# A change to a kernel

A Trainium2 kernel in Tile. Each change is traced through the code before it is run; then its result is given, and at the end why.

## The inputs

From the reference program:

~~~python
D_MODEL = 2048
BATCH = 1
SEQ = 256
DEPTH = 1
CHUNK = 64
D_MIX = D_MODEL
D_MLSTM = D_MIX // 2
MLSTM_HEADS = 4
MLSTM_HEAD_DIM = D_MLSTM // MLSTM_HEADS
D_RGLRU = D_MIX - D_MLSTM
RG_BLOCKS = 8
RG_BLOCK_DIM = D_RGLRU // RG_BLOCKS
CONV_WIDTH = 4
RG_C = 8.0
D_FF = 5632
FFN_WEIGHT = 0.5
ALPHA = float((2 * DEPTH) ** 0.25)
BETA = float((8 * DEPTH) ** -0.25)
LN_EPS = 1e-5
N_SUBLAYERS = 3
IN_COLS = 4 * D_MLSTM + 2 * MLSTM_HEADS + 2 * D_RGLRU
kernel_name = "hybrid_mlstm_rglru_macaron_block"
_drawn_inputs = setup_inputs
def setup_inputs(seed: int = 0) -> dict:
    key = jax.random.key(seed)
    ks = jax.random.split(key, 24)
    nrm = jax.random.normal
    f32 = jnp.float32
    x = nrm(ks[0], (BATCH, SEQ, D_MODEL), f32)
    c = nrm(ks[1], (BATCH, D_MODEL), f32)
    w_ada = nrm(ks[2], (DEPTH, D_MODEL, N_SUBLAYERS * 3 * D_MODEL), f32) * D_MODEL ** -0.5
    b_ada = 0.01 * nrm(ks[3], (DEPTH, N_SUBLAYERS * 3 * D_MODEL), f32)
    ffn1_w13 = nrm(ks[4], (DEPTH, D_MODEL, 2 * D_FF), f32) * D_MODEL ** -0.5
    ffn1_w2 = nrm(ks[5], (DEPTH, D_FF, D_MODEL), f32) * (D_FF ** -0.5 * BETA)
    w_in = nrm(ks[6], (DEPTH, D_MODEL, IN_COLS), f32) * D_MODEL ** -0.5
    f_start = 4 * D_MLSTM + MLSTM_HEADS
    b_in = 0.01 * nrm(ks[7], (DEPTH, IN_COLS), f32)
    b_in = b_in.at[:, f_start:f_start + MLSTM_HEADS].add(
        jnp.linspace(3.0, 6.0, MLSTM_HEADS, dtype=f32))
    mlstm_norm_g = 1.0 + 0.02 * nrm(ks[8], (DEPTH, MLSTM_HEADS, MLSTM_HEAD_DIM), f32)
    rg_conv_w = nrm(ks[9], (DEPTH, CONV_WIDTH, D_RGLRU), f32) * CONV_WIDTH ** -0.5
    rg_conv_b = 0.01 * nrm(ks[10], (DEPTH, D_RGLRU), f32)
    rg_wa = nrm(ks[11], (DEPTH, RG_BLOCKS, RG_BLOCK_DIM, RG_BLOCK_DIM), f32) * RG_BLOCK_DIM ** -0.5
    rg_ba = 0.01 * nrm(ks[12], (DEPTH, D_RGLRU), f32)
    rg_wx = nrm(ks[13], (DEPTH, RG_BLOCKS, RG_BLOCK_DIM, RG_BLOCK_DIM), f32) * RG_BLOCK_DIM ** -0.5
    rg_bx = 0.01 * nrm(ks[14], (DEPTH, D_RGLRU), f32)
    a_pow = jax.random.uniform(ks[15], (DEPTH, D_RGLRU), f32, 0.9, 0.999)
    p = a_pow ** (1.0 / RG_C)
    rg_lambda = jnp.log(p) - jnp.log1p(-p)
    w_out = nrm(ks[16], (DEPTH, D_MIX, D_MODEL), f32) * (D_MIX ** -0.5 * BETA)
    ffn2_w13 = nrm(ks[17], (DEPTH, D_MODEL, 2 * D_FF), f32) * D_MODEL ** -0.5
    ffn2_w2 = nrm(ks[18], (DEPTH, D_FF, D_MODEL), f32) * (D_FF ** -0.5 * BETA)
    ln_g = 1.0 + 0.02 * nrm(ks[19], (DEPTH, N_SUBLAYERS, D_MODEL), f32)
    ln_b = 0.01 * nrm(ks[20], (DEPTH, N_SUBLAYERS, D_MODEL), f32)
    return {"x": x, "c": c, "w_ada": w_ada, "b_ada": b_ada,
            "ffn1_w13": ffn1_w13, "ffn1_w2": ffn1_w2,
            "w_in": w_in, "b_in": b_in, "mlstm_norm_g": mlstm_norm_g,
            "rg_conv_w": rg_conv_w, "rg_conv_b": rg_conv_b,
            "rg_wa": rg_wa, "rg_ba": rg_ba, "rg_wx": rg_wx, "rg_bx": rg_bx,
            "rg_lambda": rg_lambda, "w_out": w_out,
            "ffn2_w13": ffn2_w13, "ffn2_w2": ffn2_w2,
            "ln_g": ln_g, "ln_b": ln_b}
def setup_inputs(seed=0):
    import zlib
    import numpy as np
    out = dict(_drawn_inputs(seed))
    spreads = {}
    factors = {'b_ada': 4.294,
     'mlstm_norm_g': 8.0,
     'rg_conv_b': 8.0,
     'rg_ba': 8.0,
     'rg_bx': 8.0,
     'ln_b': 2.912}
    for name, (base, spread) in spreads.items():
        noise = np.random.default_rng([zlib.crc32(name.encode()), seed]).standard_normal(out[name].shape)
        drawn = base * np.exp(spread * noise) if base else spread * noise
        out[name] = __import__('jax').numpy.asarray(drawn.astype(out[name].dtype))
    for name, factor in factors.items():
        out[name] = (out[name] * factor).astype(out[name].dtype)
    return out
~~~

## The kernel

This version passes the check below. Parts that the changes do not touch are left out, as marked.

~~~python
from contextlib import ExitStack, contextmanager
from itertools import chain
import numpy as np
import concourse.bass as bass
import concourse.tile as tile
from concourse import mybir
from concourse._compat import with_exitstack
from concourse.masks import make_identity
F32 = mybir.dt.float32
F32R = mybir.dt.float32r
AF = mybir.ActivationFunctionType
ALU = mybir.AluOpType
P = 128
D = 2048
S = 256
KT = D // P
NT = S // P
DFF = 5632
NFF = DFF // P
H = 4
DH = 256
CW = 4
RG_C = 8.0
ALPHA = float(2.0 ** 0.25)
EPS = 1e-5
GRP = 8
STAGES = (3, 4, 4, 5)
RAMP = 24
KEPT = 3
EARLY = ((0, 0), (0, 1), (1, 0), (1, 1))
# ... lines 31 to 38 stand in the diff
    cst = ctx.enter_context(tc.tile_pool(name="cst", bufs=1))
    big = ctx.enter_context(tc.tile_pool(name="big", bufs=1))
    wp = ctx.enter_context(tc.tile_pool(name="wp", bufs=1))
    psp = ctx.enter_context(tc.tile_pool(name="psp", bufs=8, space=bass.MemoryType.PSUM))
    sm = ctx.enter_context(tc.tile_pool(name="sm", bufs=4))
    ph = ctx.enter_context(tc.tile_pool(name="ph", bufs=1))
    def slot(name, dtype=F32):
        return ph.tile([P, SLOT], dtype, tag="slot", bufs=6, name=name)
    def spare():
        return [slot(w, F32R)[:, 0:2048] for w in ("sh", "sl")]
    def bank(name):
        return psp.tile([P, 512], F32, tag="ps", name=name)
    wide = [False]
    n_raw = [1]
    def raw_tile(name):
        n_raw[0] += wide[0]
        if wide[0] and n_raw[0] % 3 == 0:
            return slot(name)[:, 0:D]
# ... lines 57 to 65 stand in the diff
        raw, name, into = tile
        hi, lo = into() if into else [wp.tile([P, 2048], F32R, tag=w, bufs=3, name=w[0] + name) for w in ("hi", "lo")]
        step = 512 if fine[0] else 2048
        cols = [slice(c, c + step) for c in range(0, 2048, step)]
        for w in cols:
            act.copy(cut(hi, w), like(raw[:, w], hi))
        for w in cols:
            low.tensor_sub(cut(lo, w), like(raw[:, w], lo), cut(hi, w).bitcast(F32))
        return hi, lo
    def load_w(src, name, into=None):
        return split(load(src, name, into), nc.scalar, nc.vector)
    def cut(t, w):
        return t[:, w] if len(t.shape) == 2 else t[:, w.start // P:w.stop // P, :]
    def like(ap, t):
        return ap if len(t.shape) == 2 else ap.rearrange("p (a b) -> p a b", b=P)
    class Pinned:
        def __init__(self, engine):
            self.engine = engine
            self.last = None
        def __getattr__(self, op):
            def issue(*args, **kw):
                self.last = getattr(self.engine, op)(*args, **kw)
                tc.keep_in_program_order(self.last)
                return self.last
            return issue
    V, A, G, T, Q = (Pinned(e) for e in (nc.vector, nc.scalar, nc.gpsimd, nc.tensor, nc.sync))
# ... lines 92 to 94 left out
    def behind():
        with ExitStack() as stack:
            for e in (V, A, G):
                stack.enter_context(tc.issue_after(e.last.ins))
            yield
    ident = cst.tile([P, P], F32, name="ident")
    make_identity(nc, ident)
    mhalf = cst.tile([P, 1], F32, name="mhalf")
    nc.gpsimd.memset(mhalf, -0.5)
    def rows_of(ps, col):
        for k in range(4):
            T.matmul(ps[:, k * P:(k + 1) * P], col[:, k:k + 1].to_broadcast([P, P]), ident, start=True, stop=True)
# ... lines 107 to 113 stand in the diff
    c_rows = [bank(f"pc{n}") for n in range(4)]
# ... lines 115 to 128 stand in the diff
        raw = raw_tile(f"ada{i}") if raw is None else raw
        base = badac[:, s, j, kt:kt + 1]
        cs = [slice(n * D // parts, (n + 1) * D // parts) for n in range(parts)]
        for c in cs:
            queue().dma_start(raw[:, c], a["w_ada"][i][:, c])
        for n, c in enumerate(cs):
            to = adac[:, s, j, kt:kt + 1] if n == parts - 1 else sc[:, n:n + 1]
            vec.tensor_tensor_reduce(raw[:, c], raw[:, c], scb[:, c], 1.0, base, ALU.mult, ALU.add, to)
            base = to
    def ada_until(s, j, kt):
        while any(key == (s, j, kt) for _, key in todo):
            ada_tile(V if wide[0] else nc.vector)
    def tick():
        credit[0] += credit[1]
        while todo and credit[0] >= 1.0:
            credit[0] -= 1.0
            ada_tile(V if wide[0] else nc.vector)
    def gate_rows(s, weight):
        ps = bank(f"adag{s}")
        nc.tensor.transpose(ps[0:KT, 0:P], adac[:, s, 2, :], ident)
# ... lines 149 to 155 stand in the diff
        r = sm.tile([P, 1], F32, tag="rs", name="rs" + name)
        nc.gpsimd.tensor_tensor(r, v, mhalf, op=ALU.pow)
        return r
    def modulate(s, ns, k0, k, act=nc.scalar, vec=nc.vector, kept=None):
        for kt in range(k0, k0 + k, 2):
            w = min(2, k0 + k - kt)
            ps = bank(f"tu{s}_{kt}")
            for j in range(w):
                for t in range(NT):
                    nc.tensor.transpose(ps[:, j * S + t * P:j * S + (t + 1) * P],
                                        ns[t][:, (kt + j) * P:(kt + j + 1) * P], ident)
            u = sm.tile([P, 2, S], F32, tag="u", bufs=2, name=f"u{s}_{kt}")
            if kept is not None:
# ... lines 169 to 173 left out
            cast = act.copy(uh[:, kt:kt + w, :], u[:, 0:w, :])
            end = vec.tensor_sub(ul[:, kt:kt + w, :], u[:, 0:w, :], uh[:, kt:kt + w, :].bitcast(F32))
        return cast, end
    def ln_rows(s):
        gb = []
        for w in ("ln_g", "ln_b"):
            r = raw_tile(f"{w}{s}")
            nc.sync.dma_start(r, a[w][s:s + 1, :].to_broadcast([P, D]))
            gb.append(r)
        return gb
    def both(k):
        return u2[:, k].rearrange("p w b -> p (w b)")
    def stat_u(ps, hl):
        hi, lo = hl
        for k in range(KT):
# ... lines 189 to 203 stand in the diff
        tk = slice(t * P, (t + 1) * P)
        o = like(ps, hi)
        for j in range(4):
            w = slice(j * 512, (j + 1) * 512)
            T.matmul(o, uh[:, 4 * k + j, tk], cut(hi, w), start=first and j == 0, stop=False)
            T.matmul(o, uh[:, 4 * k + j, tk], cut(lo, w), start=False, stop=False)
        between()
        if both:
            mov_low(ps, hl, k, t, last)
    def mov_low(ps, hl, k, t, last=False):
        o = like(ps, hl[0])
# ... lines 215 to 223 stand in the diff
    def rows(k):
        return lambda: [u2[:, i:i + 4].rearrange("p a w b -> p (a w b)") for i in (k, k + 4)]
    def residual(s, t, n, y, sts, add=None):
        c = slice(n * 512, (n + 1) * 512)
        g = sm.tile([P, 512], F32, tag="gy", bufs=2, name=f"gy{s}{t}{n}")
        nc.vector.tensor_mul(g, y, gate[:, c])
        (add or (nc.gpsimd if sts else nc.vector)).tensor_add(x[:, t, c], x[:, t, c], g)
        if sts:
            nc.vector.bn_stats(sts[t][:, n, :], x[:, t, c])
    def scale_x():
        for t in range(NT):
            A.mul(x[:, t, :], x[:, t, :], ALPHA)
    def rstd_in_order(var, nm, sign=1.0):
        v = sm.tile([P, 1], F32, tag="ve", name="ve" + nm)
        G.tensor_scalar(v, var, sign, EPS, op0=ALU.mult, op1=ALU.add)
        r = sm.tile([P, 1], F32, tag="rs", name="rs" + nm)
        G.tensor_tensor(r, v, mhalf, op=ALU.pow)
        return r
    def boundary(s, ps, hls, order, mm, sts, following, gated=False):
        cs = [slice(c, c + 512) for c in range(0, D, 512)]
        ready = ()
        if following:
            tiles, nm, ready, in_slots, fill, has_time, turn_at = following
            fw = {k: load(tiles[k], f"{nm}{k}", spare if k in in_slots else None) for k in ready}
# ... lines 248 to 253 left out
        def products(t):
            for n in order[t]:
                if (t, n) not in ps:
                    ps[t, n] = bank(f"tl{s}{t}{n}")
                end = mm(ps[t, n], t, n)
            return end
        def take(t, n):
            gy = ps[t, n]
            if not gated:
                gy = sm.tile([P, 512], F32, tag="gy", bufs=2, name=f"gy{s}{t}{n}")
# ... lines 264 to 277 left out
                diag = sm.tile([P, 512], F32, tag="gy", bufs=2, name=f"dm{s}{t}")[:, 0:P]
# ... lines 279 to 291 left out
                    junk = sm.tile([P, 512], F32, tag="gy" if t else "u", bufs=2, name=f"junk{s}{t}{n}")
# ... lines 293 to 328 left out
        def u_high(t, u, k, on_vector=False):
            to = uh[:, 4 * k:4 * k + 4, t * P:(t + 1) * P]
# ... lines 331 to 334 left out
        def u_low(t, u, k):
            tk = slice(t * P, (t + 1) * P)
# ... lines 337 to 340 left out
            return [wp.tile([P, 2048], F32R, tag=w, bufs=3, name=w[0] + name) for w in ("hi", "lo")]
        def high(raw, hl, i0=0, i1=4):
# ... lines 343 to 356 left out
        mrb, sums, tots = {}, {}, {}
# ... lines 358 to 365 left out
        end = products(1)
# ... lines 367 to 383 left out
        hl = {**fw, **{k: place(f"{nm}{k}") for k in late}}
# ... lines 385 to 441 left out
        for i, (ps, raw, k, j, first, last) in enumerate(whole):
# ... lines 443 to 471 left out
        if two:
            high(raw_of[late[1]], hl[late[1]], 2, 4)
            low(raw_of[late[1]], hl[late[1]])
        u_low(1, us[3], 3)
        mov_u(ps1, hl[3], 3, 1, False, True)
# ... lines 477 to 482 left out
        fine[0] = False
        nxt.append(([ps0, ps1], nps, more_hl, raws))
    def met(passed, src, nm):
        _, ps, hl, raws = passed
        pss = [ps, bank(f"{nm}b1")]
        alone = [k for k in range(4) if k not in raws]
        for k in range(4):
            if k:
                hl = split((raws[k], f"{nm}b{k}", None), nc.scalar, nc.vector) if k in raws else load_w(src[k], f"{nm}b{k}")
            if k in alone:
                mov_t(pss[0], hl, uh, ul, k * 4, 0, not raws and k == 0, k == alone[-1])
            mov_t(pss[1], hl, uh, ul, k * 4, 1, k == 0, k == 3)
# ... lines 495 to 524 stand in the diff
                swiglu(b, t, pg[t], pv[t])
        def swiglu(b, t, g, v):
            sg = sm.tile([P, 512], F32, tag="u", bufs=2, name=f"sg{s}{b}{t}")
            nc.scalar.activation(sg, g, AF.Silu)
            nc.vector.tensor_mul(sg, sg, v)
            to_turn.append((b, t, sg))
        def turn_one(end):
            if not to_turn:
                return
            b, t, sg = to_turn.pop(0)
            hth, htl = hts[4 * b // GRP]
            i = 4 * b % GRP
            tk = slice(t * P, (t + 1) * P)
            ps = bank(f"th{b}{t}")
            with tc.issue_after(end.ins):
                for j in range(4):
                    nc.tensor.transpose(ps[:, j * P:(j + 1) * P], sg[:, j * P:(j + 1) * P], ident)
            ps = ps.rearrange("p (a b) -> p a b", a=4)
            nc.scalar.copy(hth[:, i:i + 4, tk], ps)
            nc.vector.tensor_sub(htl[:, i:i + 4, tk], ps, hth[:, i:i + 4, tk].bitcast(F32))
            if to_make:
                swiglu(*to_make.pop(0))
        room = [r[:, 512 * i:512 * (i + 1)] for r in (*yacc, gate, x[:, 0, :], x[:, 1, :]) for i in range(4)]
        part = {}
# ... lines 549 to 552 left out
        def ramp(ns):
# ... lines 554 to 556 left out
            ns, turned, spent, rest = ns()
            for st, k in enumerate(STAGES):
                credit[:] = 0.0, RAMP_RATE[st]
                first, last = st == 0, st == len(STAGES) - 1
# ... lines 561 to 564 left out
                hls = {} if first else {0: ahead}
# ... lines 566 to 576 left out
                def products(b, p, pss, j0, j1, pe=nc.tensor):
                    order = [(t, j) for t in range(NT) for j in range(j0, j1)]
                    for t, j in order if b or p else sorted(order, key=lambda tj: tj[1]):
                        tk = slice(t * P, (t + 1) * P)
                        i = (2 * b + p) * k + j
                        hi, lo = tile_of(i // 4)
                        w = slice(i % 4 * 512, (i % 4 + 1) * 512)
                        go = j == 0 and (first or b != KEPT)
                        end = j == k - 1 and (last or b != KEPT)
# ... lines 586 to 589 left out
                if first:
# ... lines 591 to 608 left out
                    def whole(b, p, j):
                        i = 2 * b + p
                        for t in range(NT):
                            end = T.matmul(held[b, p][t], us[j // 2][:, j % 2, t * P:(t + 1) * P],
# ... lines 613 to 623 left out
                    for kt, spot in ((1, free), (2, None)):
# ... lines 625 to 629 left out
                        for g in EARLY:
                            end = whole(*g, kt)
# ... lines 632 to 634 left out
                for b in range(RAMP // 4):
                    for p in range(2):
# ... lines 637 to 647 left out
                        if (b, p) in held:
                            pss = held[b, p]
                        else:
                            pss = banks(b, p)
                            with ExitStack() as stack:
                                for m in made if b < 2 else ():
                                    stack.enter_context(tc.issue_after(m.ins))
                                if st == 1 and (b, p) == (0, 0):
                                    for j in range(k):
                                        for t in range(NT):
                                            end = nc.tensor.matmul(
                                                pss[t], unsplit[j][:, t * P:(t + 1) * P],
                                                ahead[0][:, j * 512:(j + 1) * 512], start=j == 0, stop=j == k - 1)
                                else:
                                    end = products(b, p, pss, 0, k)
                                for i in range(k if first else 0, 0 if last else min(3 * k, ((2 * b + p + 3) * k + 3) // 4)):
                                    tile_of(i)
                        if b != KEPT:
                            for t in range(NT):
                                if first:
                                    A.copy(part[b, p][t], pss[t])
                                else:
                                    (nc.vector if last else V).tensor_add(part[b, p][t], part[b, p][t], pss[t])
                        if first and b < 2 and p:
                            tile_of(4 + b)
                        turn_one(end)
                    if last and b < 4:
                        g, v = (kept if b == KEPT else {p: part[b, p] for p in range(2)}).values()
                        for t in range(NT):
                            swiglu(b, t, g[t], v[t])
                n_w += 3 * k
# ... lines 679 to 685 stand in the diff
                    nc.scalar.dma_start(rgp, a["rgp"])
                to_make.extend((b, t, part[b, 0][t], part[b, 1][t]) for b in (4, 5) for t in range(NT))
# ... lines 688 to 700 stand in the diff
            nk = len(grp) // 4
            for n in range(4):
                c = slice(n * 512, (n + 1) * 512)
                pss = [bank(f"py{gi}_{n}_{t}") for t in range(NT)]
                for k in range(nk):
                    kg = grp[0] // 4 + k
                    end = mov_w(pss, load_w(w2[kg * 4 + n], f"w2{s}_{kg}_{n}"), hth, htl, k * 4,
                                k == 0, k == nk - 1)
                    if n or k:
                        turn_one(end)
                for t in range(NT):
                    if gi == 0:
                        evac.append(nc.scalar.copy(yacc[t][:, c], pss[t]))
                    else:
                        nc.vector.tensor_add(yacc[t][:, c], yacc[t][:, c], pss[t])
        ps_last = {}
        def g2_kept(gi):
            hth, htl = hts[gi]
            for t in range(NT):
                for n in range(4):
                    ps_last[t, n] = bank(f"tl{s}{t}{n}")
            for n in range(4):
                for k in range(2):
                    hl = load_w(w2[(2 * gi + k) * 4 + n], f"w2{s}_{2 * gi + k}_{n}")
                    for t in range(NT):
# ... lines 726 to 789 stand in the diff
        fine[0] = True
# ... lines 791 to 796 stand in the diff
        nc.vector.tensor_scalar_add(q, z, 2.0)
        nc.vector.reciprocal(q, q)
        nc.vector.tensor_mul(z, z, q)
        nc.vector.tensor_mul(q, z, z)
        nc.vector.tensor_scalar_mul(dst, q, 1.0 / 17)
        for k in (15, 13, 11, 9, 7, 5, 3):
            nc.vector.scalar_tensor_tensor(dst, dst, 1.0 / k, q, op0=ALU.add, op1=ALU.mult)
        nc.vector.scalar_tensor_tensor(dst, dst, 1.0, z, op0=ALU.add, op1=ALU.mult)
        nc.vector.tensor_scalar_mul(dst, dst, 2.0)
# ... lines 806 to 809 left out
    def softplus_lambda():
        lam = rgp[:, 7, :]
        log1p_exp_neg(sp8, lam, spt[:, 2, :], spt[:, 3, :])
        nc.vector.tensor_scalar(spt[:, 4, :], lam, -1.0, 0.0, op0=ALU.mult, op1=ALU.max)
# ... lines 814 to 816 left out
    def mixer(following):
# ... lines 818 to 824 left out
        def proj(i0, n, dst, after=None):
# ... lines 826 to 833 left out
            r = sm.tile([P, 512], F32, tag="gy", bufs=2, name=name)
            nc.scalar.dma_start(r, src[:, c].to_broadcast([P, 512]))
            return r
        for n in range(2):
            c = slice(n * 512, (n + 1) * 512)
            w = [a["w_vo"][8 + n * 4 + k] for k in range(4)]
            if n == 0:
                passed = nxt.pop()
                pss = passed[0]
                credit[:] = -2.0, MIX_RATE
                og = slot("og")[:, 0:2048].rearrange("p (t d) -> p t d", t=NT)
            else:
                pss = met(passed, w, "o1")
# ... lines 847 to 856 left out
        hl = wp.tile([P, 2048], F32R, tag="hi", bufs=3, name="hif").rearrange("p (a b) -> p a b", b=P)
# ... lines 858 to 861 left out
        ig, fg, lf, z4, q4 = [ggt[0:4, i * S:(i + 1) * S] for i in range(5)]
# ... lines 863 to 1011 left out
        sts = new_stats(s)
        pss = {}
# ... lines 1014 to 1046 left out
        fine[0] = True
        order = ((2, 3, 0, 1), (2, 0, 3, 1))
        hls = {k: load_w(a["w_out"][k * 4 + 3], f"wo3{k}", {1: rows(8), 3: spare}.get(k)) for k in order[0]}
        def last(ps, t, n):
            for i, k in enumerate(order[t]):
                ah, al = (uh, ul) if k < 2 else (rh, rl)
                mov_t(ps, hls[k], ah, al, k % 2 * 4, t, i == 0, i == 3)
        boundary(s, {}, hls, ((3,), (3,)), last, sts, following)
    def start():
# ... lines 1056 to 1068 left out
        for t in range(NT):
# ... lines 1070 to 1075 left out
            nb = sm.tile([P, 1], F32, tag="nb", name=f"nbx{t}")
            if t == 0:
                V.tensor_scalar_add(badac[:, :, 1, :], badac[:, :, 1, :], 1.0)
# ... lines 1079 to 1082 left out
            mom.append((r, nb))
            c = slice(0, STAGES[0] * P)
            A.activation(n0[t][:, c], x[:, t, c], AF.Identity, bias=nb, scale=r)
            for j in range(STAGES[0]):
                T.transpose(turned[j][:, t * P:(t + 1) * P], n0[t][:, j * P:(j + 1) * P], ident)
            if t == 0:
                silu_rows()
            idle(spent[1], (13, 10)[t])
        def rest():
            c = slice(STAGES[0] * P, D)
            for t in range(NT):
                r, nb = mom[t]
                A.activation(n0[t][:, c], x[:, t, c], AF.Identity, bias=nb, scale=r)
        return n0, turned, spent, rest
    nxt = []
# ... lines 1098 to 1104 stand in the diff
    out += [(2, j, kt) for kt in range(KT) for j in range(2)] + [(2, 2, kt) for kt in range(KT)]
    return out
def _cols(w):
    k, n = w.shape
    return np.ascontiguousarray(w.reshape(k // P, P, n // P, P).transpose(2, 1, 0, 3)).reshape(n // P, P, k)
def _rows(w):
    k, n = w.shape
    return np.ascontiguousarray(w.reshape(k // 512, 4, P, n // 512, 512).transpose(0, 3, 2, 1, 4)).reshape(
        k // 512, n // 512, P, 2048)
def _chan(v):
    return np.ascontiguousarray(v.reshape(-1, P).T)
def _layout(x, c, w_ada, b_ada, ffn1_w13, ffn1_w2, w_in, b_in, mlstm_norm_g, rg_conv_w, rg_conv_b, rg_wa, rg_ba,
# ... lines 1117 to 1120 left out
    w = w_ada[0].reshape(D, 3, 3, KT, P).transpose(1, 2, 3, 4, 0)
    o["w_ada"] = np.stack([w[t] for t in _ada_tiles()])
    o["b_ada"] = _chan(b_ada[0])
    for i, (w13, w2) in enumerate(((ffn1_w13, ffn1_w2), (ffn2_w13, ffn2_w2)), 1):
        o[f"w13_{i}"] = np.concatenate([
            _rows(np.ascontiguousarray(w13[0][:, c + v:c + v + 512])).reshape(-1, P, 2048)
# ... lines 1127 to 1129 left out
    k0, tiles = 0, []
# ... lines 1131 to 1171 left out
~~~

## The check

Each version is built for the chip and then run in the instruction-level simulator with its race detector on. The run must end, and the outputs must be finite and agree with the reference within bounds. A version can fail by a data race, a semaphore race, a deadlock, NaN or inf, wrong values, a read of memory that it has not written, or a refusal by the build. The simulator fills memory that was never written with NaN and refuses most reads of bytes that still belong to an earlier tile. Tile gives a tile its slot at its first write; tiles of one tag take their slots in the order in which the code first writes them, while other ready work may be reordered; a deadlock over slots is found when the kernel is built.

## Change 1, to the kernel above

~~~diff
--- before.py
+++ after.py
@@ -31,8 +31,18 @@
 RAMP_RATE = (1.0, 0.8, 1.0, 0.6)
 FFN1_RATE = 0.88
 MIX_RATE = 0.5
-FFN2_RATE = 0.3
+FFN2_RATE = (0.8, 0.3)
 SLOT = 2176
+DOUBLE = ()
+BY_DMA = ()
+class Held:
+    def __init__(self, tile):
+        self.tile = tile
+    def __getitem__(self, key):
+        if isinstance(self.tile, list):
+            p, t, c = key
+            return self.tile[t][p, c]
+        return self.tile[key]
 @with_exitstack
 def block_kernel(ctx: ExitStack, tc: tile.TileContext, a: dict, out: bass.AP):
     nc = tc.nc
@@ -57,9 +67,9 @@
         return wp.tile([P, 2048], F32, tag="raw", bufs=4, name=name)
     credit = [0.0, 0.0]
     fine = [False]
-    def load(src, name, into=None):
+    def load(src, name, into=None, raw=None):
         tick()
-        raw = raw_tile("r" + name)
+        raw = raw or raw_tile("r" + name)
         queue().dma_start(raw, src)
         return raw, name, into
     def split(tile, act, low):
@@ -107,7 +117,9 @@
     def idle(ps, n):
         for _ in range(n):
             T.matmul(ps[:, 0:P], ident, ident, start=True, stop=True)
-    scb = big.tile([P, D], F32, name="scb")
+    def row_tile(name):
+        return big.tile([P, D], F32, tag="row", bufs=2, name=name)
+    scb = row_tile("scb")
     sc = cst.tile([P, KT], F32, name="sc")
     nc.scalar.dma_start(sc, a["c"])
     nc.scalar.activation(sc, sc, AF.Silu)
@@ -115,14 +127,18 @@
     idle(c_rows[3], 9)
     for n in range(4):
         rows_of(c_rows[n], sc[:, 4 * n:4 * n + 4])
-    x = big.tile([P, NT, D], F32, name="x")
+    def tokens(name):
+        return big.tile([P, NT, D], F32, tag="x", name=name)
+    x = Held(tokens("x0"))
     u2 = big.tile([P, KT, 2, S], F32R, name="u2")
     uh, ul = u2[:, :, 0, :], u2[:, :, 1, :]
     badac = cst.tile([P, 3, 3, KT], F32, name="badac")
     adac = cst.tile([P, 3, 3, KT], F32, name="adac")
     modc = adac[:, :, 0:2, :]
-    gate = big.tile([P, D], F32, name="gate")
-    rowd = ctx.enter_context(tc.tile_pool(name="dr", bufs=1, space=bass.MemoryType.DRAM)).tile([KT, P], F32, name="rowd")
+    gate = Held(row_tile("gate0"))
+    dr = ctx.enter_context(tc.tile_pool(name="dr", bufs=1, space=bass.MemoryType.DRAM))
+    rowd = dr.tile([KT, P], F32, name="rowd")
+    xd = dr.tile([P, NT, D], F32, name="xd")
     todo = list(enumerate(_ada_tiles()))
     def ada_tile(vec=nc.vector, parts=1, raw=None):
         i, (s, j, kt) = todo.pop(0)
@@ -149,7 +165,9 @@
         row = sm.tile([KT, P], F32, tag="grow", bufs=1, name=f"grow{s}")
         nc.scalar.mul(row, ps[0:KT, 0:P], weight)
         nc.gpsimd.dma_start(rowd, row)
-        nc.gpsimd.dma_start(gate, rowd.rearrange("a b -> (a b)").rearrange("(o n) -> o n", o=1).to_broadcast([P, D]))
+        if s == 2:
+            gate.tile = row_tile("gate2")
+        nc.gpsimd.dma_start(gate[:, :], rowd.rearrange("a b -> (a b)").rearrange("(o n) -> o n", o=1).to_broadcast([P, D]))
     def rstd_of(var, name):
         v = sm.tile([P, 1], F32, tag="ve", name="ve" + name)
         nc.gpsimd.tensor_scalar_add(v, var, EPS)
@@ -189,15 +207,15 @@
             nc.tensor.matmul(ps, hi[:, k * P:(k + 1) * P], both(k), start=k == 0, stop=False)
         for k in range(KT):
             nc.tensor.matmul(ps[:, 0:S], lo[:, k * P:(k + 1) * P], uh[:, k, :], start=False, stop=k == KT - 1)
-    def mov_t(ps, hl, acth, actl, k0, t, first, last):
+    def mov_t(ps, hl, acth, actl, k0, t, first, last, pe=nc.tensor, **kw):
         hi, lo = hl
         tk = slice(t * P, (t + 1) * P)
         for j in range(4):
             w = slice(j * 512, (j + 1) * 512)
             o = like(ps, hi)
-            nc.tensor.matmul(o, acth[:, k0 + j, tk], cut(hi, w), start=first and j == 0, stop=False)
-            nc.tensor.matmul(o, acth[:, k0 + j, tk], cut(lo, w), start=False, stop=False)
-            end = nc.tensor.matmul(o, actl[:, k0 + j, tk], cut(hi, w), start=False, stop=last and j == 3)
+            pe.matmul(o, acth[:, k0 + j, tk], cut(hi, w), start=first and j == 0, stop=False, **kw)
+            pe.matmul(o, acth[:, k0 + j, tk], cut(lo, w), start=False, stop=False, **kw)
+            end = pe.matmul(o, actl[:, k0 + j, tk], cut(hi, w), start=False, stop=last and j == 3, **kw)
         return end
     def mov_u(ps, hl, k, t, first, last, between=lambda: None, both=True):
         hi, lo = hl
@@ -215,9 +233,9 @@
         for j in range(4):
             w = slice(j * 512, (j + 1) * 512)
             T.matmul(o, ul[:, 4 * k + j, t * P:(t + 1) * P], cut(hl[0], w), start=False, stop=last and j == 3)
-    def mov_w(pss, hl, acth, actl, k0, first, last):
+    def mov_w(pss, hl, acth, actl, k0, first, last, pe=nc.tensor):
         for t in range(NT):
-            end = mov_t(pss[t], hl, acth, actl, k0, t, first, last)
+            end = mov_t(pss[t], hl, acth, actl, k0, t, first, last, pe)
         return end
     def half(t):
         return lambda: [u[:, :, t * P:(t + 1) * P] for u in (uh, ul)]
@@ -495,30 +513,27 @@
         return pss
     def new_stats(s):
         return [sm.tile([P, 4, 6], F32, tag="sts", bufs=2, name=f"sts{s}{t}") for t in range(NT)]
-    def ffn(s, w13, w2, start, following=None):
+    def ffn(s, w13, w2, start, following):
         yacc = [slot(f"yacc{t}")[:, 0:D] for t in range(NT)]
         groups = [list(range(g, min(g + GRP, NFF))) for g in range(0, NFF, GRP)]
         hts = {}
         to_turn = []
         to_make = []
         evac = []
-        b0 = RAMP // 4 if start else 0
+        b0 = RAMP // 4
         sts = new_stats(s)
         def new_h(gi):
             hts[gi] = [slot(f"{w}{gi}", F32R)[:, 0:GRP * S].rearrange("p (a b) -> p a b", a=GRP) for w in ("hth", "htl")]
-        def rows_block(b, passed=None):
+        def rows_block(b):
             i = 8 * (b - b0)
-            if passed:
-                pg, pv = passed[0], met(passed, w13[4:8], f"fv{s}")
-            else:
-                pg = [bank(f"fg{s}{b}{t}") for t in range(NT)]
-                for k in range(4):
-                    end = mov_w(pg, load_w(w13[i + k], f"fg{s}_{b}{k}"), uh, ul, k * 4, k == 0, k == 3)
-                    if k in (1, 2):
-                        turn_one(end)
-                pv = [bank(f"fv{s}{b}{t}") for t in range(NT)]
-                for k in range(4):
-                    mov_w(pv, load_w(w13[i + 4 + k], f"fv{s}_{b}{k}"), uh, ul, k * 4, k == 0, k == 3)
+            pg = [bank(f"fg{s}{b}{t}") for t in range(NT)]
+            for k in range(4):
+                end = mov_w(pg, load_w(w13[i + k], f"fg{s}_{b}{k}"), uh, ul, k * 4, k == 0, k == 3)
+                if k in (1, 2):
+                    turn_one(end)
+            pv = [bank(f"fv{s}{b}{t}") for t in range(NT)]
+            for k in range(4):
+                mov_w(pv, load_w(w13[i + 4 + k], f"fv{s}_{b}{k}"), uh, ul, k * 4, k == 0, k == 3)
             if 4 * b // GRP not in hts:
                 new_h(4 * b // GRP)
             for t in range(NT):
@@ -679,7 +694,7 @@
                 k0 += k
         def g1(gi):
             grp = groups[gi]
-            if start and gi == 2:
+            if gi == 2:
                 new_h(gi)
                 with tc.issue_after(evac[-1].ins):
                     nc.scalar.dma_start(bq, a["b_s"])
@@ -688,13 +703,12 @@
                 for t in range(NT):
                     swiglu(*to_make.pop(0))
                 return
-            if start and gi == 3:
+            if gi == 3:
                 for t in range(NT):
                     nc.scalar.dma_start(x[:, t, :], a["x"][t * P:(t + 1) * P, :])
                 scale_x()
             for b in range(grp[0] // 4, grp[-1] // 4 + 1):
-                if b or start:
-                    rows_block(b)
+                rows_block(b)
         def g2(gi):
             grp = groups[gi]
             hth, htl = hts[gi]
@@ -726,64 +740,23 @@
                         end = mov_t(ps_last[t, n], hl, hth, htl, k * 4, t, k == 0, False)
                     if n or k:
                         turn_one(end)
-        def closing(gi):
-            kgs = [(kg, hts[kg // 2], kg % 2 * 4) for kg in (2 * gi - 2, 2 * gi - 1, 2 * gi)]
-            pss, hls = {}, {}
-            def gated(k, into=None):
-                tile = load(w2[kgs[k][0] * 4 + 3], f"w2{s}l{k}", into)
-                for c in range(0, D, 512):
-                    nc.vector.tensor_mul(tile[0][:, c:c + 512], tile[0][:, c:c + 512], gate[:, 1536:])
-                hls[k] = split(tile, nc.scalar, nc.vector)
-            for i, (n, k) in enumerate(((0, 0), (0, 1), (1, 0), (0, 2), (1, 1), (1, 2), (2, 0), (2, 1), (2, 2))):
-                kg, h, k0 = kgs[k]
-                if not k:
-                    pss[n] = [bank(f"tl{s}{t}{n}") for t in range(NT)]
-                end = mov_w(pss[n], load_w(w2[kg * 4 + n], f"w2{s}_{kg}_{n}"), *h, k0, not k, k == 2)
-                if i:
-                    turn_one(end)
-                if i in (2, 5):
-                    gated(i // 2, half(i // 5))
-                if k == 2:
-                    for t in range(NT):
-                        residual(s, t, n, pss[n][t], sts, nc.vector)
-            credit[:] = 0.0, 0.0
-            fine[0] = True
-            gated(0)
-            def last(ps, t, n):
-                for i, (_, h, k0) in enumerate(kgs):
-                    end = mov_t(ps, hls[i], *h, k0, t, i == 0, i == 2)
-                return end
-            boundary(s, {}, hls, ((3,), (3,)), last, sts, None, True)
-        done = 0
-        if start is not None:
-            ramp(start)
-            credit[:] = 0.0, FFN1_RATE
-            done = 2
-            g2(0)
-        else:
-            credit[:] = -2.0, FFN2_RATE
-            rows_block(0, nxt.pop())
-        for gi in range(done, len(groups)):
+        ramp(start)
+        credit[:] = 0.0, FFN1_RATE
+        g2(0)
+        for gi in range(2, len(groups)):
             g1(gi)
-            if gi == 2 and not start:
-                scale_x()
             if gi == len(groups) - 2:
                 ada_until(s, 2, KT - 1)
                 gate_rows(s, 0.5)
                 credit[0] -= 2.0
-            if gi == len(groups) - 1 and following:
-                credit[:] = 0.0, 0.0
+            if gi == len(groups) - 1:
                 g2_kept(gi - 1)
-            elif gi == len(groups) - 1:
-                closing(gi)
-            elif gi:
+            else:
                 g2(gi - 1)
                 if gi == len(groups) - 2:
                     for t in range(NT):
                         for n in range(4):
                             residual(s, t, n, yacc[t][:, n * 512:(n + 1) * 512], None)
-        if not following:
-            return
         ada_until(s + 1, 1, KT - 1)
         hth, htl = hts[len(groups) - 1]
         credit[:] = 0.0, 0.0
@@ -791,6 +764,248 @@
         hls = [load_w(w2[(NFF // 4 - 1) * 4 + n], f"w2{s}l{n}", (spare, half(0), half(1), None)[n]) for n in range(4)]
         boundary(s, ps_last, hls, ((0, 1, 2, 3), (3, 0, 1, 2)),
                  lambda ps, t, n: mov_t(ps, hls[n], hth, htl, 0, t, False, True), sts, following)
+    def last_ffn(s, w13, w2):
+        n_b = NFF // 4
+        yacc = [slot(f"yacc{t}")[:, 0:D] for t in range(NT)]
+        sts = new_stats(s)
+        hts, to_turn = {}, []
+        def swiglu(b, t, g, v):
+            sg = sm.tile([P, 512], F32, tag="u", bufs=2, name=f"sg{s}{b}{t}")
+            nc.scalar.activation(sg, g, AF.Silu)
+            nc.vector.tensor_mul(sg, sg, v)
+            to_turn.append((b, t, sg))
+        def turn_one(end):
+            if not to_turn:
+                return
+            b, t, sg = to_turn.pop(0)
+            if b not in hts:
+                h = slot(f"ht{b}", F32R)[:, 0:2048].rearrange("p (w a b) -> p w a b", w=2, a=4)
+                hts[b] = h[:, 0], h[:, 1]
+            hth, htl = hts[b]
+            tk = slice(t * P, (t + 1) * P)
+            ps = bank(f"th{b}{t}")
+            with tc.issue_after(end.ins):
+                for j in range(4):
+                    nc.tensor.transpose(ps[:, j * P:(j + 1) * P], sg[:, j * P:(j + 1) * P], ident)
+            ps = ps.rearrange("p (a b) -> p a b", a=4)
+            nc.scalar.copy(hth[:, :, tk], ps)
+            nc.vector.tensor_sub(htl[:, :, tk], ps, hth[:, :, tk].bitcast(F32))
+        def rows_block(b, passed=None):
+            i = 8 * b
+            if passed:
+                pg, pv = passed[0], met(passed, w13[4:8], f"fv{s}")
+            else:
+                pg = [bank(f"fg{s}{b}{t}") for t in range(NT)]
+                for k in range(4):
+                    end = mov_w(pg, load_w(w13[i + k], f"fg{s}_{b}{k}"), uh, ul, k * 4, k == 0, k == 3)
+                    if k in (1, 2):
+                        turn_one(end)
+                pv = [bank(f"fv{s}{b}{t}") for t in range(NT)]
+                for k in range(4):
+                    mov_w(pv, load_w(w13[i + 4 + k], f"fv{s}_{b}{k}"), uh, ul, k * 4, k == 0, k == 3)
+            for t in range(NT):
+                swiglu(b, t, pg[t], pv[t])
+        def sums(q, to):
+            f = raw_tile(f"sums{q}").rearrange("p (a b) -> p a b", b=P)
+            for t in range(NT):
+                tk, k = slice(t * P, (t + 1) * P), slice(8 * q, 8 * q + 8)
+                nc.vector.tensor_add(f[:, 8 * t:8 * t + 8, :], uh[:, k, tk].bitcast(F32), ul[:, k, tk].bitcast(F32))
+            a11, a12, a21, a22 = (f[:, 4 * i:4 * i + 4, :] for i in range(4))
+            nc.vector.tensor_sub(a22, a21, a22)
+            nc.vector.tensor_sub(a21, a21, a11)
+            nc.vector.tensor_sub(a11, a22, a11)
+            nc.vector.tensor_add(a12, a12, a11)
+            hi, lo = to()
+            nc.scalar.copy(hi, f)
+            nc.vector.tensor_sub(lo, f, hi.bitcast(F32))
+            return hi, lo
+        def in_x():
+            both = big.tile([P, 2, KT, P], F32R, tag="x", name="ws0")
+            return both[:, 0], both[:, 1]
+        def in_slot():
+            return [t.rearrange("p (a b) -> p a b", b=P) for t in (
+                slot("ws1", F32R)[:, 0:2048], big.tile([P, D], F32R, tag="row", bufs=2, name="ws1l"))]
+        def yx_tile(kgs, n, k, pss, first, last):
+            hth, htl = hts[kgs[k]]
+            return mov_w(pss, load_w(w2[kgs[k] * 4 + n], f"w2{s}_{kgs[k]}_{n}"), hth, htl, 0, first, last, T)
+        def x_tiles(kgs, ns):
+            for n in ns:
+                pss = [bank(f"py{kgs[0]}_{n}_{t}") for t in range(NT)]
+                for k in range(2):
+                    yield yx_tile(kgs, n, k, pss, not k, k == 1)
+                c = slice(n * 512, (n + 1) * 512)
+                for t in range(NT):
+                    if kgs[0] == 0:
+                        nc.scalar.copy(yacc[t][:, c], pss[t])
+                    else:
+                        nc.vector.tensor_add(yacc[t][:, c], yacc[t][:, c], pss[t])
+        def fast_block(b, ws, xs, plan):
+            i = 8 * b
+            quads = len(ws)
+            dma = b in BY_DMA
+            W, vec = {}, nc.vector
+            f, ps = {}, {}
+            done = {}
+            def part(bk, hl, h, k0, t, first, last, again=False):
+                return mov_t(bk, hl, *h, k0, t, first, last, T, skip_group_check=again)
+            def fresh(q, k, row=False):
+                n = f"fw{s}_{b}{2 * q + k}"
+                return load(w13[i + 2 * q + k], n, None, row_tile(n) if row else None)
+            def halves(tile, w=""):
+                return split((tile[0], tile[1] + w, None), nc.scalar, nc.vector)
+            def seen(key, tag, bk, q):
+                if q == 0:
+                    f[key] = sm.tile([P, 512], F32, tag=tag, bufs=2, name=f"f{key}{s}{b}")
+                    nc.scalar.copy(f[key], bk)
+                else:
+                    vec.tensor_add(f[key], f[key], bk)
+            def at(key):
+                if key not in ps:
+                    ps[key] = bank(f"f{key}{b}")
+                return ps[key]
+            n_at, count = {}, {}
+            single = quads == 1
+            uses = {"2": quads + 2 * single, "4": quads + 2 * single, "5": quads, "3": quads}
+            def normal(key, hl, h, k0, t):
+                n_at[key] = n_at.get(key, 0) + 1
+                return part(at(key), hl, h, k0, t, n_at[key] == 1, n_at[key] == uses[key])
+            u = uh, ul
+            vs = []
+            for w in plan:
+                q = done.get(w, 0)
+                done[w] = q + 1
+                ku = 8 * q
+                if w == "P1":
+                    W["a", q] = fresh(q, 0, q == 0)
+                    if q:
+                        del ps["1"]
+                    end = part(at("1"), halves(W["a", q]), u, ku, 0, True, True)
+                    seen("1", "u", at("1"), q)
+                elif w == "P5":
+                    W["c", q] = fresh(q, 4, not DOUBLE and 4 <= b < n_b - 1)
+                    a, c = W["a", q], W["c", q]
+                    vec.tensor_sub(a[0], c[0], a[0])
+                    hl = halves(a, "p")
+                    if dma:
+                        nc.gpsimd.dma_start(c[0], w13[i + 2 * q + 5], accum_op=ALU.add)
+                    normal("5", hl, ws[q], 12, 0)
+                    if q == quads - 1:
+                        f["5"] = sm.tile([P, 512], F32, tag="gy", bufs=2, name=f"f5{s}{b}")
+                        nc.scalar.copy(f["5"], at("5"))
+                elif w == "P6":
+                    d = W["d", q] = fresh(q, 5, q == 1)
+                    vec.scalar_tensor_tensor(a[0], a[0], -1.0, d[0], op0=ALU.mult, op1=ALU.subtract)
+                    hl = halves(a, "q")
+                    if dma:
+                        nc.gpsimd.dma_start(a[0], w13[i + 2 * q + 1], accum_op=ALU.add)
+                    part(at("1"), hl, ws[q], 0, 0, False, True, True)
+                    seen("2", "gy", at("1"), q)
+                elif w == "P3":
+                    if single:
+                        part(at("5"), halves(d), ws[q], 4, 0, False, False, True)
+                    else:
+                        normal("3", halves(d), ws[q], 4, 0)
+                        if q:
+                            vec.tensor_add(f["2"], f["2"], f["5"])
+                            vec.tensor_add(f["2"], f["2"], at("3"))
+                elif w == "P7":
+                    c = W["c", q]
+                    if not dma:
+                        vec.tensor_add(c[0], c[0], d[0])
+                    part(at("1"), halves(c, "q"), ws[q], 8, 0, False, True, True)
+                    seen("3", "u", at("1"), q)
+                    if q:
+                        vec.tensor_add(f["5"], f["5"], f["3"])
+                elif w == "P2":
+                    W["b", q] = fresh(q, 1)
+                    normal("2", halves(W["b", q]), u, ku + 4, 0)
+                elif w == "P4":
+                    if not dma:
+                        vec.tensor_add(a[0], a[0], W["b", q][0])
+                    normal("4", halves(a, "r"), u, ku + 4, 1)
+                elif w == "G":
+                    hl = load_w(w13[i + 2 + q], f"fw{s}_{b}{2 + q}")
+                    for t in range(NT):
+                        normal("24"[t], hl, u, 8 + 4 * q, t)
+                elif w == "V":
+                    vs = [load_w(w13[i + 6 + k], f"fw{s}_{b}{6 + k}") for k in range(2)]
+                    for t in range(NT):
+                        for k in range(2):
+                            part(at("51"[t]), vs[k], u, 8 + 4 * k, t, False, k == 1, True)
+                    vec.tensor_add(f["2"], f["2"], at("5"))
+                    vec.tensor_add(f["5"], f["5"], at("1"))
+                elif w == "X":
+                    end = next(xs)
+                elif w == "t":
+                    turn_one(end)
+                for key, to in (("2", "1"), ("4", "3")):
+                    if n_at.get(key) == uses[key] and key not in count and to in f and done.get("P7", 0) == quads:
+                        count[key] = 1
+                        vec.tensor_add(f[to], f[to], at(key))
+                        nc.scalar.activation(f[to], f[to], AF.Silu)
+            for _ in xs:
+                assert False
+            for t, (h, v) in enumerate((("1", "2"), ("3", "5"))):
+                vec.tensor_mul(f[h], f[h], f[v])
+                to_turn.append((b, t, f[h]))
+        credit[:] = 0.0, FFN2_RATE[0]
+        rows_block(0, nxt.pop())
+        scale_x()
+        nc.gpsimd.dma_start(xd, x.tile)
+        rows_block(1)
+        credit[1] = FFN2_RATE[1]
+        ws = [sums(0, in_x)]
+        S4 = "P1 t X t P5 X P6 P3 X P7 P2 G P4 G X V".split()
+        S2 = "P1 t G t P5 X P6 P3 G P7 P2 X P4 V".split()
+        D6 = "P1 t X t P5 X P6 P3 X P7 P2 P4 P1 X P5 X P6 P3 X P7 P2 P4".split()
+        for b in range(2, n_b - 1, 2):
+            kgs = (b - 2, b - 1)
+            if b == 4:
+                ada_until(s, 2, KT - 1)
+                if DOUBLE:
+                    ws.append(sums(1, in_slot))
+            if b in DOUBLE:
+                fast_block(b, ws, x_tiles(kgs, (0, 1, 2)), D6)
+                fast_block(b + 1, ws[:1], x_tiles(kgs, (3,)), S2)
+            else:
+                fast_block(b, ws[:1], x_tiles(kgs, (0, 1)), S4)
+                fast_block(b + 1, ws[:1], x_tiles(kgs, (2, 3)), S4)
+        gate_rows(s, 0.5)
+        for t in range(NT):
+            for n in range(4):
+                c = slice(n * 512, (n + 1) * 512)
+                nc.vector.tensor_mul(yacc[t][:, c], yacc[t][:, c], gate[:, c])
+            nc.gpsimd.dma_start(yacc[t], xd[:, t, :], accum_op=ALU.add)
+        x.tile = yacc
+        pss, hls = {}, {}
+        kgs = tuple(range(n_b - 3, n_b))
+        def begun():
+            pss[0] = [bank(f"tl{s}{t}0") for t in range(NT)]
+            for k in range(2):
+                yield yx_tile(kgs, 0, k, pss[0], not k, False)
+        fast_block(n_b - 1, ws[:1], begun(), S2)
+        def gated(k, into=None):
+            tile = load(w2[kgs[k] * 4 + 3], f"w2{s}l{k}", into)
+            for c in range(0, D, 512):
+                nc.vector.tensor_mul(tile[0][:, c:c + 512], tile[0][:, c:c + 512], gate[:, 1536:])
+            hls[k] = split(tile, nc.scalar, nc.vector)
+        for i, (n, k) in enumerate(((1, 0), (1, 1), (0, 2), (1, 2), (2, 0), (2, 1), (2, 2))):
+            if not k:
+                pss[n] = [bank(f"tl{s}{t}{n}") for t in range(NT)]
+            end = mov_w(pss[n], load_w(w2[kgs[k] * 4 + n], f"w2{s}_{kgs[k]}_{n}"), *hts[kgs[k]], 0, not k, k == 2)
+            turn_one(end)
+            if i in (0, 3):
+                gated(1 + i // 3, half(i // 3))
+            if k == 2:
+                for t in range(NT):
+                    residual(s, t, n, pss[n][t], sts, nc.vector)
+        fine[0] = True
+        gated(0)
+        def last(ps, t, n):
+            for i in range(3):
+                end = mov_t(ps, hls[i], *hts[kgs[i]], 0, t, i == 0, i == 2)
+            return end
+        boundary(s, {}, hls, ((3,), (3,)), last, sts, None, True)
     def log1p_exp_neg(dst, src, z, q):
         nc.vector.scalar_tensor_tensor(z, src, -1.0, src, op0=ALU.mult, op1=ALU.max)
         nc.scalar.activation(z, z, AF.Exp, scale=-1.0)
@@ -1098,7 +1313,7 @@
     ffn(0, a["w13_1"], a["w2_1"], start, (a["w_vo"][8:16], "o", (0, 2, 1), (2,), (2, 3), False, 10))
     softplus_lambda()
     mixer((a["w13_2"][0:8], "f", (0, 1), (1,), (), True, 6))
-    ffn(2, a["w13_2"], a["w2_2"], None)
+    last_ffn(2, a["w13_2"], a["w2_2"])
 def _ada_tiles():
     out = [(0, j, kt) for kt in range(KT) for j in range(2)] + [(0, 2, kt) for kt in range(KT)]
     out += [(1, j, kt) for kt in range(KT) for j in range(2)] + [(1, 2, kt) for kt in range(KT)]
~~~

### Trace

1. Hunks in order.
- Constants: `FFN2_RATE` becomes a pair; `DOUBLE` and `BY_DMA` are empty; class `Held`.
- `load` takes `raw`.
- `scb` and the gate share tag "row", bufs=2; `x` is `Held` over tag "x"; DRAM tile `xd` is new.
- `gate_rows` makes `gate2` for s=2.
- `mov_t` takes `pe` and keywords, `mov_w` takes `pe`.
- `ffn` loses its second-FFN paths and one credit reset.
- `last_ffn`: `sums`, `x_tiles`, `fast_block`, a new tail, `hts` of one slot per block.
- The last call becomes `last_ffn(2, ...)`.

2. `ffn(0)`. `b0 = RAMP // 4` is 6, as with `start` before. The loop runs gi 2..5; gi=4 does `g2(3)`, gi=5 does `g2_kept(4)`. The lost `credit[:] = 0.0, 0.0` only lets ticks issue ada tiles inside `g2_kept`, and `ada_until(s + 1, 1, KT - 1)` follows anyway. No result changes.

3. `Held`. `x[:, t, c]` passes a triple to the tile, or after `x.tile = yacc` to `yacc[t][p, c]`. `residual`, `scale_x` and `g1` all use triples. The uses in `boundary` are partly left out. The gate DMA was changed to `gate[:, :]`, so it gets an access pattern and not the wrapper.

4. Space. `scb` and `gate` were 8192 bytes each; "row" is 2 × 8192. `ws0` is 2·16·128·4 = 16384 bytes, exactly x's 2·2048·4. Each `ht` uses 2048 of 2176 columns. There is no SBUF growth.

5. Are the products right? Write A11, A12 for token half 0 at k 0..3 and 4..7, A21, A22 for half 1; B11 = w13[i], B21 = w13[i+1], B12 = w13[i+4], B22 = w13[i+5]. `sums` lays f as 8t..8t+7 and leaves: index 12 = A21−A22, index 8 = A21−A11, index 0 = A21−A22−A11, index 4 = A12+A21−A22−A11.
This is Winograd's form with A12, A22, B21, B22 negated. P5 = (A21−A22)(B12−B11) uses index 12. P6 uses index 0 with `a*-1 - d` = −T1−B22. P7 uses index 8 with c+d, both signs flipped. P3 uses index 4 with d, both flipped. P4 = A22·(T2+B21), added.

6. Sums. at("1") holds P1, then P1+P6, then P1+P6+P7. f1 = P1 plus at("2") = P2+G0. f2 = P1+P6 plus at("5") = P5+P3+V0. f3 = P1+P6+P7 plus at("4") = P4+G1. f5 = P5 plus at("1") = P1+P6+P7+V1. By expansion these are gate t0, value t0, gate t1, value t1. The products `(("1", "2"), ("3", "5"))` pair them properly. The algebra closes.

7. PSUM flags. `uses["2"]` = `uses["4"]` = 1+2 = 3: P2 (or P4) and two G. In S4, "2" counts P2, G, G and "4" counts G, P4, G; both reach 3 at the second G, after P7, so Silu fires before the final mul. In S2, G, G come first, P2 and P4 finish the counts, again after P7. "5" starts in P5 with count 1 of 1; P3 and V continue with `first` False. The Trainium skill's PSUM page says a matmul without `first_mm` adds where the bit is set. Each bank is one whole 512-column tile, so no other group's start clears it. Reads between stages are ordered by Tile.

8. Generator counts. S4 has four X; `x_tiles(kgs, (0, 1))` yields 2·2 = 4. S2 has two; `begun()` yields 2. `for _ in xs: assert False` resumes once, performs the last evacuation in `x_tiles` (`begun()` has none), and ends.

9. Is `hts` written before X reads it? `rows_block(1)` turns block 0 at k=1,2. In b=2, "P1 t" turns (1,0), X k=0 reads hts[0], the second t turns (1,1), X k=1 reads hts[1]. For b=4, kgs (2,3): hts[3] is completed by the same two t before the second X. For b=10, X reads hts[8] and hts[9] after both t. In the tail, turns at i=0 and i=1 finish hts[10] before (0,2) at i=2. yacc covers kgs 0..7, the tail 8..10: eleven in all.

10. Slots of tag "u". In b=2 both slots hold sg(1,0) and sg(1,1) when P1 copies f1, yet the turn comes after in the code. Does this lock? f1 waits for the transposes of sg(1,0); those need only P1's last matmul and a bank, whose first write follows at("1"). They do not depend on f1. P6, which adds onto at("1"), waits for f1 but stands later on `T`. The next block repeats this with f1 and f3. No cycle. "gy" holds f5 and f2, both freed by the closing muls.

11. Tag "row". Live after the mixer: `scb`; gate0 is no longer read. b=2 and b=3 each take one row tile for P1, whose last read is P4 of the same block. At b=4 `ada_until(s, 2, KT - 1)` empties `todo`, freeing `scb` before P5 asks for a second row. Slots come from a free pool, so `scb` being oldest does not block fw2_20. After block 9, gate2 takes one; block 10 takes one for P1 and none for P5 since `b < n_b - 1` is false. Closes.

12. Tags "raw", "slot", "ps". In b=2, c and d hold two raw tiles, with X or an ada tile a third and fourth that free themselves: within 4. "slot": two yacc and ht0..ht3 make 6; ht4 is first written in b=5, after X of b=3 last read ht0. "ps": four block banks, two X pairs at a hand-over, and th transient; the first pair is evacuated before the second is requested. V holds two hi/lo pairs of three.

13. x's bytes. `scale_x()` then `dma_start(xd, x.tile)` precede `sums(0, in_x)`, whose write waits for x0's release. No read of x stands between that and `x.tile = yacc`.

14. Accumulating DMA. `nc.gpsimd.dma_start(yacc[t], xd[:, t, :], accum_op=ALU.add)` is fp32 to fp32, SBUF destination. The Trainium skill's DMA page makes accumulate SWDGE only, and GpSimd it is. That page warns of another access to the same bytes in between: the gate muls come before and the residual adds after, all on the same tile, so Tile's semaphores order them. xd is a pool tile written earlier, hence tracked.

15. Operand rules. Each vector op with a PSUM input has one. `scalar_tensor_tensor` has two SBUF inputs from partition 0. F32R operands in ws come from `scalar.copy` and `tensor_sub` into F32R. `raw = raw or raw_tile(...)` and `skip_group_check` depend on builder behaviour not printed; nothing printed contradicts them.

16. Tail. gated(1) writes `half(0)`, gated(2) `half(1)` after block 10's last u reads; gated(0) uses ordinary hi/lo. `hls` keys 0..2 match `last`. Columns 0..2 go through residual, 3 through `boundary` with `gated` true, as in the removed `closing`.

17. Weighing. No fault was found in algebra, counts, slots or ordering. The riskiest new access is ws0 over x's slot, closed by the `xd` copy before it and the accumulate into yacc after. Residual risk lies in left-out `boundary` lines and builder keywords. The forecast is a pass.

Verdict before the run: it passes the check (chance of passing: 79 in 100).

### Result

The version passed the check. It also gave the right result on a Trainium2 chip.

## Why change 1 passed

A near version deadlocked:

~~~text
DeadlockException: Deadlock detected!
Tile fw2_104_12301 (needed by I-12302, InstDMACopy from kernel.py::73) is waiting for a slot of tag 'row' of pool 'big' (bufs=2); all of that tag's slots are held by fw2_100_12233, gate2_12221.
Tile rw22_9_0_12461 (needed by I-12462, InstDMACopy from kernel.py::73) is waiting for a slot of tag 'raw' of pool 'wp' (bufs=4); all of that tag's slots are held by rfw2_101_12441, rfw2_103_12392, rfw2_105_12355, rw22_8_0_12325.
If the tiles on a line above must be live at the same time, raise bufs= for their tag or give some of them another tag.
  line 1383, in kernel: with tile.TileContext(nc, schedule_with_timeline_sim=True) as tc:
~~~

From that version to this one:

~~~diff
--- before.py
+++ after.py
@@ -883,5 +883,5 @@
                     seen("1", "u", at("1"), q)
                 elif w == "P5":
-                    W["c", q] = fresh(q, 4, single and b >= 4)
+                    W["c", q] = fresh(q, 4, not DOUBLE and 4 <= b < n_b - 1)
                     a, c = W["a", q], W["c", q]
                     vec.tensor_sub(a[0], c[0], a[0])
~~~

The tightest place is tag "row", two slots shared by `scb`, `gate0`, `gate2` and the weight tiles that `fresh` puts there. The rule, from the message and from Tile: a first write waits until one of the tag's slots is free.

Before block 10, `gate_rows(s, 0.5)` writes `gate2`. It stays live to the tail, where `gated` and `residual` read `gate`. Block 10's P1 takes the other slot as `fw2_100`; that tile is `a`, rewritten at P5 and P6 and last read at P4.

The near version's `single and b >= 4` is true at b=10, so P5 asked for a third row tile. The message shows exactly that: `fw2_104` waits, held by `fw2_100` and `gate2`. P4, which would free `fw2_100`, reads `a` as P5 and P6 have rewritten it, and P5's rewrite needs `fw2_104`, so the wait cannot end. The second line, `rw22_9_0` waiting on "raw", is likely a consequence. The four held raw tiles are those of the first X (`rw22_8_0`), P6 (`rfw2_105`), the second G (`rfw2_103`) and P2 (`rfw2_101`), all after P5 in the code. They are read by P6's `scalar_tensor_tensor`, which needs P5's `a`, and by splits whose `hi` and `lo` tiles come after those of P5's split, which waits for `fw2_104`.

In this version `4 <= b < n_b - 1` is false at b=10 (`n_b` is 11), so `c` goes to "raw" with its four slots. Blocks 4 to 9 still use two row tiles, which fits because `gate2` is not yet written and `ada_until(s, 2, KT - 1)` has ended `scb`'s reads.

The trace in hindsight. Step 11 decided it: "block 10 takes one for P1 and none for P5 since `b < n_b - 1` is false", the very line that separates the two versions. The result settles the doubts of step 15 about `raw = raw or raw_tile(...)` and `skip_group_check`, and step 11's premise that `scb` being the oldest tile does not block `fw2_20`. It also settles step 3's open uses in `boundary`, which rested on left-out lines. Step 12 argued the "raw" count only for b=2; block 10 holds `c` and `d` there in the same way, and the pass agrees. The correct run on a chip, not the simulator pass, speaks for the order of steps 13 and 14 there.

To carry over. When long-lived and short-lived tiles are put under one tag, count the live tiles at each loop trip, the last one above all, and check that no tile waits for a slot whose holder is released only by later work that itself depends on the waiting tile.
